# A change to a kernel

A Trainium2 kernel in Tile. Each change is traced through the code before it is run; then its result is given, and at the end why.

## The inputs

From the reference program:

~~~python
D_MODEL = 1024
BATCH = 1
SEQ = 256
DEPTH = 2
GRID_W = 64
CTX_LEN = 256
EPS = 1e-6
N_HEADS = 8
HEAD_DIM = 64
V_DIM = 2 * HEAD_DIM
QK_W = N_HEADS * 2 * HEAD_DIM
ATTN_W = N_HEADS * V_DIM
ROPE_HALF = HEAD_DIM // 2
ROPE_BASE = 10000.0
Q_BLOCK = 128
POOL_SIZES = (2, 4, 8, 16)
N_POOL_GROUPS = 4
POOL_W = D_MODEL
POOL_G = POOL_W // N_POOL_GROUPS
CONV_W = D_MODEL
CONV_K = 3
N_BRANCH = 3
N_MOD = 6
N_KEYS = 128
N_EXPERTS = N_KEYS * N_KEYS
PEER_HEADS = 8
PEER_TOPK = 16
PEER_QDIM = 256
PEER_HALF = PEER_QDIM // 2
PEER_CHUNK = 128
Q_OFF = 0
K_OFF = Q_OFF + QK_W
V_OFF = K_OFF + QK_W
POOL_OFF = V_OFF + ATTN_W
CIN_OFF = POOL_OFF + POOL_W
CB_OFF = CIN_OFF + CONV_W
CC_OFF = CB_OFF + CONV_W
GATE_OFF = CC_OFF + CONV_W
IN_W = GATE_OFF + N_BRANCH * D_MODEL
PLE_DIM = 256
MIX_WIDTH = D_MODEL
RET_HEAD_DIM = 128
RET_HEADS = (MIX_WIDTH // 2) // RET_HEAD_DIM
RET_WIDTH = RET_HEADS * RET_HEAD_DIM
MOBA_HEAD_DIM = 128
MOBA_WIDTH = MOBA_HEADS * MOBA_HEAD_DIM
def setup_inputs(seed=0):
    out = dict(first_inputs(seed))
    for name, value in second_inputs(seed + 1).items():
        if name != "x":
            out[name + "_2"] = value
    return out
def setup_inputs(seed=0):
    import zlib
    import numpy as np
    out = dict(_drawn_inputs(seed))
    spreads = {}
    factors = {'q_norm_g': 5.734,
     'k_norm_g': 5.631,
     'lam_vecs': 2.861,
     'attn_norm_g': 4.069,
     'pool_scale': 3.441,
     'norm_g_2': 2.954,
     'ret_norm_g_2': 6.261,
     'q_norm_g_2': 8.0,
     'k_norm_g_2': 8.0,
     'ple_norm_g_2': 15.82}
    for name, (base, spread) in spreads.items():
        noise = np.random.default_rng([zlib.crc32(name.encode()), seed]).standard_normal(out[name].shape)
        drawn = base * np.exp(spread * noise) if base else spread * noise
        out[name] = __import__('jax').numpy.asarray(drawn.astype(out[name].dtype))
    for name, factor in factors.items():
        out[name] = (out[name] * factor).astype(out[name].dtype)
    return out
~~~

## The kernel

This version passes the check below. Parts that the changes do not touch are left out, as marked.

~~~python
import math
from contextlib import ExitStack, contextmanager
from itertools import chain, islice
import numpy as np
import concourse.bass as bass
import concourse.tile as tile
from concourse import mybir
from concourse.masks import make_identity
F32 = mybir.dt.float32
F32R = mybir.dt.float32r
F16 = mybir.dt.float16
I32 = mybir.dt.int32
# ... lines 13 to 16 left out
PSUM = bass.MemoryType.PSUM
DRAM = bass.MemoryType.DRAM
P = 128
D = 1024
KD = 8
# ... lines 22 to 24 left out
NH = 8
# ... lines 26 to 47 left out
def _layout(a):
# ... lines 49 to 74 left out
    for l in range(DEPTH):
# ... lines 76 to 79 left out
        conv = np.stack([ch(cin), ch(cb), ch(cv)], axis=1).reshape(24, P, 1024)
        wide = np.stack([_narrow(k), _narrow(q), _narrow(v)], axis=1).reshape(12, P, 2048)
        co = np.stack([ch(g2), ch(a["conv_out_w"][l])], axis=1).reshape(16, P, 1024)
        mix = np.concatenate([np.stack([ch(g1), ch(pool)], axis=1).reshape(16, P, 1024), ch(g0)], axis=0)
        pw = np.stack([_chunks(a["pool_w"][l, g]) for g in range(4)], axis=0).reshape(8, P, 256)
        pw = pw.transpose(1, 0, 2).reshape(1, P, 2048)
        o[f"wa{l}"] = np.concatenate([
            _pairs(conv), _pairs(co), wide, pw, _pairs(mix), _pairs(ch(a["w_out"][l])),
            _pairs(ch(a["peer_wq"][l]))], axis=0)
        o[f"keys{l}"] = a["peer_keys"][l].transpose(3, 0, 1, 2).reshape(P, 16 * P)
# ... lines 90 to 97 left out
        wp = _chunks(a["w_ple_2"][l]).transpose(1, 0, 2).reshape(1, P, 2048)
        o[f"wb{l}"] = np.concatenate([
            wp, wide, _pairs(zs), _pairs(ch(a["w_out_2"][l])), _pairs(ch(a["w_ple_gate_2"][l]))], axis=0)
        o[f"p{l}"] = a["p_2"][l, 0].T.reshape(2, P, 256).transpose(1, 0, 2)
    starts = np.concatenate([[0], np.cumsum(SPANS)[:-1]])
    sel = np.stack([starts, np.diff(starts, prepend=0), np.arange(TOPK)])
# ... lines 104 to 106 left out
    ang = np.concatenate([(i // 64).astype(f)[:, None] * inv, (i % 64).astype(f)[:, None] * inv], axis=1)
    r1 = np.stack([np.cos(ang), np.sin(ang)], axis=1).astype(f)
    o["rope1"] = r1.reshape(2, P, 64).transpose(1, 0, 2)
    inv = (10000.0 ** (-np.arange(64, dtype=f) / 64)).astype(f)
    ang = i.astype(f)[:, None] * inv
    r2 = np.stack([np.cos(ang), np.sin(ang)], axis=1).astype(f)
    o["rope2"] = r2.reshape(2, P, 128).transpose(1, 0, 2)
    ic = np.zeros((4, 256), f)
    for g, wn in enumerate(POOL_SIZES):
        lo = wn // 2
        ic[g] = 1.0 / (np.clip(i + wn - lo, 0, 256) - np.clip(i - lo, 0, 256))
# ... lines 118 to 129 left out
    return {k: np.ascontiguousarray(v, dtype=f) for k, v in o.items()}
def weaver(main, n, fill, m):
    done = 0.0
    fill = iter(fill)
    for i, _ in enumerate(islice(main, n)):
        yield 0
        while done * n < (i + 1) * m:
            size = next(fill, None)
            if size is None:
                break
            done += size
            yield size
    yield from fill
def weave(main, n, fill, m):
    for _ in weaver(main, n, fill, m):
        pass
class Prog:
# ... lines 147 to 157 stand in the diff
    def wload(self, src, kind="u"):
        nc = self.nc
        raw = self.wp.tile([P, 2048], F32, tag="wraw", name="wraw", bufs=self.nraw)
        nc.sync.dma_start(raw, src)
        n = self.nunit[kind]
        out = []
        for j in range(2):
            r = raw[:, j * 1024:(j + 1) * 1024]
            hi = self.wq[kind].tile([P, 1024], F32R, tag=kind + "hi", name=kind + "hi", bufs=n)
            lo = self.wq[kind].tile([P, 1024], F32R, tag=kind + "lo", name=kind + "lo", bufs=n)
            nc.scalar.activation(hi, r, AF.Copy)
# ... lines 169 to 174 stand in the diff
    def piece(self, name, n):
        return self.ready.pop((name, n), None) or self.wload(self.g[name][n])
    def units(self, name, first, count):
        for n in range(count):
            yield from self.piece(name, first + n)
    def mm3(self, ps, terms):
        nc = self.nc
        n = len(terms)
        for i, (lh, ll, rh, rl) in enumerate(terms):
            nc.tensor.matmul(ps, lh, rh, start=(i == 0), stop=False)
            nc.tensor.matmul(ps, lh, rl, start=False, stop=False)
            nc.tensor.matmul(ps, ll, rh, start=False, stop=(i == n - 1))
    def chunk_mm(self, unit, xh, xl, t0, t1, nk=KD, koff=0):
        ps = self.pm.tile([P, 512], F32, tag="mm", name="ps_mm")
        wh, wl = unit
        o = ps[:, :t1 - t0]
        self.mm3(o, [(wh[:, k * P:(k + 1) * P], wl[:, k * P:(k + 1) * P],
                      xh[:, koff + k, t0:t1], xl[:, koff + k, t0:t1]) for k in range(nk)])
        return o
    def chunks_mm(self, units, xh, xl, t0, t1, ks=range(KD), pss=None):
        pss = pss or [self.pm.tile([P, 512], F32, tag="mm", name="ps_mm") for _ in units]
        for n, k in enumerate(ks):
            for ps, (wh, wl) in zip(pss, units):
# ... lines 198 to 201 left out
    def split(self, hi, lo, src, dve=False):
        nc = self.nc
        if dve:
            nc.vector.tensor_copy(hi, src)
        else:
            nc.scalar.activation(hi, src, AF.Copy)
        nc.vector.tensor_tensor(lo, src, hi.bitcast(F32), op=ALU.subtract)
    def sumsq(self, T):
        return {"T": T, "acc": None, "last": []}
    def sumsq_add(self, st, src, k, gather="pool"):
        nc, T = self.nc, st["T"]
        gather = {"pool": nc.gpsimd, "dve": nc.vector, None: None}[gather]
        sq = self.sp.tile([P, 512], F32, tag="t2k", name="sq")
        nc.scalar.activation(sq[:, :T], src, AF.Square)
        if gather is None:
            st["last"].append(sq)
# ... lines 218 to 225 left out
        eng.tensor_tensor(st["acc"][:, :T], st["acc"][:, :T], sq[:, :T], op=ALU.add)
    def rstd(self, st, pool=None):
        nc, T = self.nc, st["T"]
        nt = T // P
        if pool:
            src, tag, bufs = pool
            new = lambda shape, t, nm: src.tile(shape, F32, tag=tag, name=nm, bufs=bufs)
        else:
            new = lambda shape, t, nm: self.pn.tile(shape, F32, tag=t, name=nm)
        r = self.tp.tile([P, 4], F32, tag="s8", name="rst")
        n = len(st["last"])
        if n == 1:
            ps = new([P, 4], "ss0", "ps_ss")
            pss = [ps[:, tt:tt + 1] for tt in range(nt)]
        else:
            pss = [new([P, 4], f"ss{tt}", "ps_ss")[:, 0:1] for tt in range(nt)]
        for i, sq in enumerate(st["last"]):
            for tt in range(nt):
                nc.tensor.matmul(pss[tt], sq[:, tt * P:(tt + 1) * P], self.mean, start=(i == 0), stop=(i == n - 1))
        if n == 1:
            nc.vector.tensor_scalar(r[:, :nt], ps[:, :nt], EPS, None, op0=ALU.add)
        else:
            for tt in range(nt):
                nc.vector.tensor_scalar(r[:, tt:tt + 1], pss[tt], EPS, None, op0=ALU.add)
        nc.gpsimd.tensor_tensor(r[:, :nt], r[:, :nt], self.mhalf[:, :nt], op=ALU.pow)
        y = new([P, 512], "y", "ps_y")
        for tt in range(nt):
            nc.tensor.matmul(y[:, tt * P:(tt + 1) * P], r[:, tt:tt + 1].to_broadcast([P, P]), self.ident, start=True, stop=True)
        return y[:, :T]
    def norm_split(self, h, st, scale, shift, segs, pool=None, out=None, first=0):
        nc = self.nc
        y = self.rstd(st, pool)
        xh, xl = out or [self.xp.tile([P, KD, 512], F32R, tag=nm, name=nm) for nm in ("xh", "xl")]
        for k in range(KD):
            n1 = self.sp.tile([P, 512], F32, tag="t2k", name="n1")
            for s, t0, t1 in segs:
                t = slice(t0, t1)
                yt = y[:, t0 - first:t1 - first]
                if scale is None:
# ... lines 265 to 277 left out
        xh = self.xp.tile([P, KD, 512], F32R, tag="xh", name="xh")
        xl = self.xp.tile([P, KD, 512], F32R, tag="xl", name="xl")
# ... lines 280 to 289 left out
    def normps(self, bufs=1):
        with self.tc.tile_pool(name="pn", bufs=bufs, space=PSUM, reuse_waits="tile") as self.pn:
# ... lines 292 to 296 left out
    def consts(self, tmp, first):
        nc, g, cp = self.nc, self.g, self.cp
        def load(name, shape, pool=cp):
# ... lines 300 to 306 left out
        self.ident = cp.tile([P, P], F32, name="ident", tag="ident")
# ... lines 308 to 325 left out
        nc.scalar.activation(self.sc, cc, AF.Tanh, scale=0.5)
# ... lines 327 to 330 left out
        self.half = {}
        for l in range(DEPTH):
            hc = cp.tile([P, 24], F32, name=f"hconv{l}", tag=f"hconv{l}")
            nc.vector.tensor_scalar(hc, self.col["conv", l], 0.5, None, op0=ALU.mult)
            self.half["conv", l] = hc
            hp = cp.tile([P, 8], F32, name=f"hpsc{l}", tag=f"hpsc{l}")
# ... lines 337 to 340 left out
            nc.vector.tensor_scalar(ha, self.col["ang", l], 0.5 * (1.0 - lam_init), None, op0=ALU.mult)
# ... lines 342 to 351 left out
            for i in range(2):
                nc.vector.tensor_tensor(t[:, :64], lv[:, 128 * i:128 * i + 64], lv[:, 128 * i + 64:128 * i + 128], op=ALU.mult)
                nc.vector.tensor_reduce(dots[:, i:i + 1], t[:, :64], axis=AX.X, op=ALU.add)
            nc.scalar.activation(dots, dots, AF.Exp)
            lam = cp.tile([P, 1], F32, name=f"lam{l}", tag=f"lam{l}")
            nc.vector.tensor_scalar(lam, dots[:, 0:1], dots[:, 1:2], lam_init, op0=ALU.subtract, op1=ALU.add)
            self.half["lam", l] = lam
    def ropes(self, l, mp):
# ... lines 360 to 365 left out
        for i, nm in enumerate("qk"):
            gr = self.gain[nm] = rows[:, i * 64:(i + 1) * 64]
            c_ = mp.tile([P, 2, 64], F32, tag=f"rc{nm}", name=f"rc{nm}")
            s_ = mp.tile([P, 2, 64], F32, tag=f"rs{nm}", name=f"rs{nm}")
            bc = lambda ap: ap[:, None, :].to_broadcast([P, 2, 32])
# ... lines 371 to 375 left out
            self.rope[nm] = c_, s_
    def modulation(self, l, pairs, raws=None, pool=None, bufs=3):
        nc, g = self.nc, self.g
        for m2 in pairs:
            ps = self.pm.tile([P, 512], F32, tag="mm", name="ps_mod")
            for k in range(KD):
                src = g["wmod"][l, m2 * KD + k]
                if raws:
                    raw = raws.pop(0)
                elif pool:
                    raw = pool.tile([P, 2048], F32, tag="mraw", name="mraw", bufs=bufs)
                    nc.sync.dma_start(raw, src)
                else:
                    raw = self.wp.tile([P, 2048], F32, tag="wraw", name="wraw_m", bufs=self.nraw)
                    nc.sync.dma_start(raw, src)
                for c in range(4):
                    nc.tensor.matmul(ps[32 * c:32 * c + 32, :], self.sc[:, k, :], raw[:, c * 512:(c + 1) * 512],
                                     start=(k == 0), stop=(k == KD - 1), tile_position=(0, 32 * c))
                if k < KD - 1:
                    yield 0.18
            sb = self.sp.tile([P, 512], F32, tag="t2k", name="modsb")
            nc.scalar.activation(sb, ps, AF.Copy)
# ... lines 398 to 401 left out
            for m in (2 * m2, 2 * m2 + 1):
                mod = self.mod[:, l, m]
                b = self.col["bmod", l][:, m * 8:(m + 1) * 8]
                nc.vector.tensor_tensor(mod.rearrange("p (i j) s -> p i j s", i=2), pp[:, :, m % 2].rearrange("p j i s -> p i j s"),
                                        b.rearrange("p (i j) -> p i j", i=2)[:, :, :, None].to_broadcast([P, 2, 4, 2]), op=ALU.add)
                if m in (1, 4):
                    gn = self.col["n1" if m == 1 else "n2", l]
                    nc.vector.tensor_scalar(mod, mod, 1.0, None, op0=ALU.add)
                    nc.vector.tensor_tensor(mod, mod, gn[:, :, None].to_broadcast([P, KD, 2]), op=ALU.mult)
            yield 0.3
    def conv(self, l, xh, xl, yh, yl, mp, T):
        nc, g = self.nc, self.g
        ns = T // 256
        w = g[f"wa{l}"]
        tap = self.half["conv", l]
        it = self.units(f"wa{l}", 0, 12)
        for c in range(8):
            if c == 0:
                pin, pb, pc = [ps[:, :T] for ps in self.chunks_mm([next(it) for _ in range(3)], xh, xl, 0, T)]
            else:
                pin = self.chunk_mm(next(it), xh, xl, 0, T)
                yield 1
                pb = self.chunk_mm(next(it), xh, xl, 0, T)
                yield 1
                pc = self.chunk_mm(next(it), xh, xl, 0, T)
            cs = self.sp.tile([P, 512], F32, tag="t2k", name="cs")
            nc.scalar.activation(cs[:, :T], pc, AF.Copy)
            u = mp.tile([P, ns, 258], F32, tag="upad", name="upad", bufs=1)
            nc.gpsimd.memset(u[:, :ns, 0:1], 0.0)
            nc.gpsimd.memset(u[:, :ns, 257:258], 0.0)
            v3 = lambda ap: ap.rearrange("p (s t) -> p s t", s=ns)
            nc.vector.tensor_tensor(u[:, :ns, 1:257], v3(cs[:, :T]), v3(pin), op=ALU.mult)
            y = self.sp.tile([P, 512], F32, tag="t2k", name="yc")
            yv = v3(y[:, :T])
            nc.vector.tensor_scalar(yv, u[:, :ns, 0:256], tap[:, c:c + 1], None, op0=ALU.mult)
            for i in (1, 2):
                nc.vector.scalar_tensor_tensor(yv, u[:, :ns, i:i + 256], tap[:, i * 8 + c:i * 8 + c + 1], yv,
                                               op0=ALU.mult, op1=ALU.add)
# ... lines 440 to 446 stand in the diff
            pg = self.chunk_mm(next(it), xh, xl, 0, T)
            th = self.sp.tile([P, 512], F32, tag="t2k", name="th2")
# ... lines 449 to 456 stand in the diff
            pss = [self.pm.tile([P, 512], F32, tag="mm", name="ps_wide") for tt in tts]
            for k in range(KD):
                wh, wl = parts[k // 2]
                s = slice((k % 2) * 512, (k % 2 + 1) * 512)
                for tt, ps in zip(tts, pss):
                    t = slice(tt * P, (tt + 1) * P)
                    for i, (a, b) in enumerate(((xh, wh), (xh, wl), (xl, wh))):
                        self.nc.tensor.matmul(ps, a[:, k, t], b[:, s], start=(k == 0 and i == 0), stop=(k == KD - 1 and i == 2))
            yield from zip(tts, pss)
            return
        for tt in tts:
            ps = self.pm.tile([P, 512], F32, tag="mm", name="ps_wide")
            terms = []
            for k in range(KD):
                wh, wl = parts[k // 2]
                s = slice((k % 2) * 512, (k % 2 + 1) * 512)
                terms.append((xh[:, k, tt * P:(tt + 1) * P], xl[:, k, tt * P:(tt + 1) * P], wh[:, s], wl[:, s]))
            self.mm3(ps, terms)
            yield tt, ps
    def qk_head(self, l, nm, ps, t2):
        nc = self.nc
        sq = self.sp.tile([P, 512], F32, tag="t2k", name="qsq")
        nc.scalar.activation(sq, ps, AF.Square)
        ss = self.tp.tile([P, 8], F32, tag="s8", name="qss")
        nc.vector.tensor_reduce(ss, sq.rearrange("p (a b) -> p a b", b=64), axis=AX.X, op=ALU.add)
        rs = self.tp.tile([P, 8], F32, tag="s8", name="qrs")
        self.small_rstd(rs, ss, 64, 8)
        xr = self.sp.tile([P, 512], F32, tag="t2k", name="qxr")
        v3 = lambda ap: ap.rearrange("p (a b) -> p a b", b=64)
        v4 = lambda ap: ap.rearrange("p (t a b) -> p t a b", t=2, b=64)
        nc.vector.tensor_tensor(v3(xr), v3(ps), rs[:, :, None].to_broadcast([P, 8, 64]), op=ALU.mult)
        if t2 >= 1:
            gr = self.gain[nm]
            nc.gpsimd.tensor_tensor(v3(xr), v3(xr), gr[:, None, :].to_broadcast([P, 8, 64]), op=ALU.mult)
            return xr
        o = self.sp.tile([P, 512], F32, tag="t2k", name="qo")
        tm = self.sp.tile([P, 512], F32, tag="t2k", name="qtm")
        c_, s_ = self.rope[nm]
        nc.gpsimd.tensor_tensor(v4(o), v4(xr), c_[:, :, None, :].to_broadcast([P, 2, 4, 64]), op=ALU.mult)
        for a in range(2):
            nc.vector.tensor_tensor(v4(tm)[:, :, :, 32 * a:32 * a + 32], v4(xr)[:, :, :, 32 - 32 * a:64 - 32 * a],
                                    s_[:, :, None, 32 * a:32 * a + 32].to_broadcast([P, 2, 4, 32]), op=ALU.mult)
        nc.vector.tensor_tensor(o, o, tm, op=ALU.add)
        return o
    def narrow_mm(self, piece, xh, xl, t2):
        ps = self.pm.tile([P, 512], F32, tag="mm", name="ps_nar")
        for j in range(2):
            t = slice((2 * t2 + j) * P, (2 * t2 + j + 1) * P)
            terms = []
            for k in range(KD):
                wh, wl = piece[k // 4]
                s = slice((k % 4) * 256, (k % 4 + 1) * 256)
                terms.append((xh[:, k, t], xl[:, k, t], wh[:, s], wl[:, s]))
            self.mm3(ps[:, j * 256:(j + 1) * 256], terms)
        return ps
# ... lines 512 to 548 stand in the diff
        lam = self.half["lam", l]
# ... lines 550 to 566 stand in the diff
            mx = self.tp.tile([P, 2], F32, tag="s2", name="mx")
# ... lines 568 to 574 stand in the diff
                ei = self.sp.tile([P, 512], F32, tag="t2k", name="ei")
                nc.scalar.activation(ei[:, :nk], ss[i][:, :nk], AF.Exp, bias=mx[:, i:i + 1], scale=scale, accum_out=sm[:, i:i + 1])
                e.append(ei)
            nc.vector.reciprocal(sm, sm)
            nc.vector.tensor_tensor(sm[:, 1:2], sm[:, 1:2], lam, op=ALU.mult)
# ... lines 580 to 585 stand in the diff
            pt = self.pt.tile([P, 4, P], F32, tag="tr", name="ps_at")
            for j in range(n4):
                nc.tensor.transpose(pt[:, j, :], e[:, j * P:(j + 1) * P], self.ident)
            aTs[n] = self.sp.tile([P, 4, P], F32, tag="t2k", name="aT")
            nc.scalar.activation(aTs[n][:, :n4, :], pt[:, :n4, :], AF.Copy)
        def values(n):
            h, tt = items[n]
            V, k0 = qkvs[h // 2][2], es.pop(n)[1]
            n4 = (512 - k0) // P
            aT = aTs.pop(n)
            pv = self.pt.tile([P, P], F32, tag="tr", name="ps_pv")
            for j in range(n4):
                nc.tensor.matmul(pv, aT[:, j, :], V[:, k0 // P + j, (h % 2) * P:(h % 2 + 1) * P], start=(j == 0), stop=(j == n4 - 1))
            junk = self.tp.tile([P, P], F32, tag="s128", name="junk", bufs=4)
            s1 = self.tp.tile([P, 1], F32, tag="s2", name="os")
            nc.scalar.activation(junk, pv, AF.Square, accum_out=s1)
# ... lines 602 to 608 stand in the diff
            if n < N:
                scores(n)
            yield
            if 1 <= n <= N:
                values(n - 1)
            if n >= 2:
                h, tt = items[n - 2]
# ... lines 616 to 626 stand in the diff
        ns = T // 256
        qts = list(range(T // P))
# ... lines 629 to 635 stand in the diff
            self.mp = E(tc.tile_pool(name=f"att{l}", bufs=1, reuse_waits="tile"))
# ... lines 637 to 647 stand in the diff
                conv = self.conv(l, xh, xl, yh, yl, mp, T)
                next(conv)
                if late:
                    late()
                self.ropes(l, self.mp)
# ... lines 653 to 683 stand in the diff
                nc.sync.dma_start(invcnt, g["invcnt"][:, gi, :])
                pwr = self.sp.tile([P, 512], F32, tag="t2k", name="pwr")
                nc.sync.dma_start(pwr, w[32][:, gi * 512:(gi + 1) * 512])
                pwh = mp.tile([P, 512], F32R, tag="pwh", name="pwh")
                pwl = mp.tile([P, 512], F32R, tag="pwl", name="pwl")
                self.split(pwh, pwl, pwr)
            th1 = mp.tile([P, T], F32, tag="th", name="th1", bufs=2)
            nc.scalar.activation(th1, pg, AF.Tanh, scale=0.5)
            yield 1
            pu = self.chunk_mm(next(it), xh, xl, 0, T)
# ... lines 694 to 700 left out
            nc.scalar.activation(u[:, :, 8:264], v3(pu), AF.Copy)
            cur, n, step = u, 272, 1
            for r in range(gi + 1):
                n -= step
                nx = mp.tile([P, ns, 272], F32, tag=f"pw{r % 2}", name=f"pw{r % 2}", bufs=1)
                nc.vector.tensor_tensor(nx[:, :, :n], cur[:, :, :n], cur[:, :, step:step + n], op=ALU.add)
                cur, step = nx, step * 2
            o0 = 8 - POOL_SIZES[gi] // 2
            pool = self.sp.tile([P, 512], F32, tag="t2k", name="pooled")
            nc.gpsimd.tensor_tensor(v3(pool[:, :T]), cur[:, :, o0:o0 + 256],
                                    invcnt[:, None, :].to_broadcast([P, ns, 256]), op=ALU.mult)
            nc.vector.tensor_tensor(v3(pool[:, :T]), v3(pool[:, :T]), u[:, :, 8:264], op=ALU.subtract)
            self.split(ph[:, h % 2, :T], pl[:, h % 2, :T], pool[:, :T])
# ... lines 714 to 731 stand in the diff
            c = 2 * gi + j
# ... lines 733 to 741 stand in the diff
        sts = [self.sumsq(256) for _ in segs]
        def add(c, ps, n, t0, t1):
            self.residual(l, 2, c, hT, ps, t0, t1)
            for i, (a, b) in enumerate(segs):
                if t0 <= a and b <= t1:
                    self.sumsq_add(sts[i], hT[:, c, a:b], c)
        with ExitStack() as cx:
            mp = cx.enter_context(self.tc.tile_pool(name=f"mp4{l}", bufs=1, reuse_waits="tile"))
            self.pn = cx.enter_context(self.tc.tile_pool(name=f"pn{l}", bufs=1, space=PSUM, reuse_waits="tile"))
            mh = mp.tile([P, KD, T], F32R, tag="mh", name="mh")
            ml = mp.tile([P, KD, T], F32R, tag="ml", name="ml")
            for k in range(KD):
                self.split(mh[:, k, :T], ml[:, k, :T], merged[:, k, :T])
            it = self.units(f"wa{l}", 45, 4)
            first = self.chunks_mm([next(it) for _ in range(3)], mh, ml, 0, T)
            whole = KD if T == 256 else 6
            for c in range(whole):
                add(c, first.pop(0) if first else self.chunk_mm(next(it), mh, ml, 0, T), 0, 0, T)
            ends = [next(it) for _ in range(whole, KD)]
            xn = None
            for i, (t0, t1) in enumerate(segs):
                for c, unit in zip(range(whole, KD), ends):
                    add(c, self.chunk_mm(unit, mh, ml, t0, t1), i, t0, t1)
                if i == 0:
                    self.preload(f"wa{l}", range(49, 51))
                xn = self.norm_split(hT, sts[i], lambda k, s: self.mod[:, l, 4, k, s:s + 1],
                                     lambda k, s: self.mod[:, l, 3, k, s:s + 1], [(i, t0, t1)], out=xn, first=t0)
        self.dump(f"h{l}m", hT)
        return xn
    def residual(self, l, m, c, hT, ps, t0, t1):
        for s in range(t0 // 256, t1 // 256):
            t = slice(s * 256, (s + 1) * 256)
            self.nc.vector.scalar_tensor_tensor(hT[:, c, t], ps[:, s * 256 - t0:(s + 1) * 256 - t0], self.mod[:, l, m, c, s:s + 1],
                                                hT[:, c, t], op0=ALU.mult, op1=ALU.add)
    def peer(self, l, hT, T, xh, xl):
# ... lines 777 to 782 left out
        with ExitStack() as cx:
            E = cx.enter_context
            self.hsp = E(tc.tile_pool(name=f"hs{l}", bufs=2, reuse_waits="tile"))
            with ExitStack() as c:
                gp = c.enter_context(tc.tile_pool(name=f"picks{l}", bufs=1, reuse_waits="tile"))
                self.pa = c.enter_context(tc.tile_pool(name=f"psc{l}", bufs=2, space=PSUM, reuse_waits="tile"))
                self.pt = c.enter_context(tc.tile_pool(name=f"pg{l}", bufs=3, space=PSUM, reuse_waits="tile"))
                picks = [gp.tile([P, T], F16, tag=f"pk{i}", name=f"pk{i}") for i in range(4)]
                lead = self.lead(l, xh, xl, T, hd)
                pay = {"q": 0.0, "r": PAY[l][0], "g": PAY[l][1]}
                due = done = 0
                for kind in chain(self.select(l, xh, xl, T, gp, picks), self.expand(l, T, picks, gd)):
                    due += pay[kind]
                    while done < due and next(lead, lead) is not lead:
                        done += 1
                for _ in lead:
                    pass
                if f"route{l}" in self.dbg:
                    for i in range(4):
                        t = self.sp.tile([P, T], F32, tag="t2k", name="dbgt")
                        nc.vector.tensor_copy(t, picks[i])
                        nc.sync.dma_start(self.dbg[f"route{l}"][:, i, :T], t)
            with ExitStack() as c:
                self.pp = c.enter_context(tc.tile_pool(name=f"peerv{l}", bufs=1, reuse_waits="tile"))
                self.wq["v"] = c.enter_context(tc.tile_pool(name=f"wv{l}", bufs=1, reuse_waits="tile"))
# ... lines 808 to 811 left out
                while lead or rest:
                    for src in (rest, lead):
                        if src:
                            jobs += src.pop(0)
                keep = None
                if T == 256:
                    zero = self.sp.tile([P, 512], F32R, tag="t2k", name="zero")
                    nc.vector.tensor_scalar(zero, self.ident[:, None, :].to_broadcast([P, 4, P]), 0.0, None, op0=ALU.mult)
# ... lines 820 to 823 left out
                mods = self.modulation(1, range(3)) if l == 0 else iter(())
                for n in range(64):
                    if n % 2 == 0 and n > 1:
                        next(mods, None)
# ... lines 828 to 861 left out
    def values(self, l, job, hT, T, keep, last=False, part=None, st=None):
# ... lines 863 to 887 left out
    def select(self, l, xh, xl, T, gp, picks):
        nc, g = self.nc, self.g
        nt = T // P
        with self.tc.tile_pool(name=f"select{l}", bufs=1, reuse_waits="tile") as kp:
            keys = kp.tile([P, 16, P], F32, tag="keys", name="keys")
# ... lines 893 to 897 left out
                t = self.sp.tile([P, 256], F32, tag="t2k", name="selr")
# ... lines 899 to 902 left out
            it = self.units(f"wa{l}", 49, 8)
# ... lines 904 to 907 left out
                sc = self.sp.tile([P, 4, P], F32, tag="t2k", name="sc_sb")
# ... lines 909 to 920 left out
                qt = self.sp.tile([P, 512], F32, tag="t2k", name="qt")
# ... lines 922 to 929 left out
    def route(self, l, tt, S, I, picks, kp):
# ... lines 931 to 947 left out
        ps = kp.tile([P, 8, 16], U32, tag="psn", name="psn")
# ... lines 949 to 979 left out
        pt = self.pt.tile([P, 3, P], F32, tag="tr", name="ps_rt")
        for i, src in enumerate((d[1], d[2], te)):
# ... lines 982 to 992 left out
    def expand(self, l, T, picks, gd):
        nc = self.nc
        i1, i2, gh, gl = picks
        with self.tc.tile_pool(name=f"expand{l}", bufs=1, reuse_waits="tile") as kp:
# ... lines 997 to 1000 left out
            for n in range(T // 8 + 1):
# ... lines 1002 to 1012 left out
                if now:
# ... lines 1014 to 1017 left out
                    for t4 in range(2):
                        pg = self.pt.tile([P, 4, P], F32, tag="tr", name="ps_g")
# ... lines 1020 to 1051 left out
    def second(self, l, hT, st):
        nc, g, tc = self.nc, self.g, self.tc
        T = 256
# ... lines 1055 to 1059 left out
        with ExitStack() as c:
            mp = c.enter_context(tc.tile_pool(name=f"sb{l}", bufs=1, reuse_waits="tile"))
            self.pa = c.enter_context(tc.tile_pool(name=f"pa_s{l}", bufs=2, space=PSUM, reuse_waits="tile"))
            self.pt = c.enter_context(tc.tile_pool(name=f"pt_s{l}", bufs=2, space=PSUM, reuse_waits="tile"))
            self.po = c.enter_context(tc.tile_pool(name=f"po_s{l}", bufs=1, space=PSUM, reuse_waits="tile"))
# ... lines 1065 to 1073 left out
            mask = self.sp.tile([P, 2, 256], F32, tag="t2k", name="mask")
# ... lines 1075 to 1086 left out
            fill = chain(islice(zm, 1), islice(proj, 2), islice(zm, 1), islice(proj, 2), islice(zm, 1), islice(proj, 2), zm)
            weave(self.attention2(b, mh, ml), 20, fill, 16)
            fill = chain(self.zgate(l, range(4, 8), xh, xl, b), self.ple(l, eT, mp))
# ... lines 1090 to 1092 left out
            it = self.units(f"wb{l}", 17, 4)
# ... lines 1094 to 1102 left out
            it = self.units(f"wb{l}", 21, 4)
            first = [ps[:, :T] for ps in self.chunks_mm([next(it) for _ in range(3)], xh, xl, 0, T)]
            for k in range(KD):
                ps = first.pop(0) if first else self.chunk_mm(next(it), xh, xl, 0, T)
                th = self.sp.tile([P, 512], F32, tag="t2k", name="thg")
# ... lines 1108 to 1118 left out
        T = 256
        pt_ = self.sp.tile([P, 2, T], F32, tag="t2k", name="pT")
# ... lines 1121 to 1135 left out
    def zgate(self, l, heads, xh, xl, b):
        it = self.units(f"wb{l}", 13 + heads[0] // 2, 2)
# ... lines 1138 to 1142 left out
    def qkv2(self, l, br, xh, xl, mp, b):
# ... lines 1144 to 1146 left out
        late = []
        def turn(o, dst, tt):
            pt = self.pt.tile([P, 4, P], F32, tag="tr", name="ps_t2")
            for j in range(4):
                nc.tensor.transpose(pt[:, j, :], o[:, j * P:(j + 1) * P], self.ident)
            nc.scalar.activation(dst[:, :, tt * P:(tt + 1) * P], pt, AF.Copy)
        for qi, nm in enumerate("qkv"):
# ... lines 1154 to 1159 left out
            for tt, ps in self.wide_mm(f"wb{l}", first, xh, xl, range(2), outer=(first == 1)):
# ... lines 1161 to 1166 left out
                o = self.sp.tile([P, 512], F32, tag="t2k", name="o2")
                if br == "m":
                    ss = self.tp.tile([P, 4], F32, tag="s8", name="ss2")
                    junk = self.sp.tile([P, 512], F32, tag="t2k", name="junk2")
# ... lines 1171 to 1176 left out
                else:
                    tm = self.sp.tile([P, 512], F32, tag="t2k", name="tm2")
# ... lines 1179 to 1182 left out
                    t1, t2 = v3(tm)[:, :, 0:64], v3(tm)[:, :, 64:128]
# ... lines 1184 to 1191 left out
    def attention2(self, b, mh, ml):
        nc = self.nc
        scale = 128 ** -0.5
        items = [(h, tt) for h in range(4) for tt in range(2)]
        es, aTs, ons, po = {}, {}, {}, None
        def scores(n):
            h, tt = items[n]
            nk = (tt + 1) * P
            ps = self.pa.tile([P, 512], F32, tag="at", name="ps_s2")
            nc.tensor.matmul(ps[:, :nk], b["qm"][:, h, tt * P:(tt + 1) * P], b["km"][:, h, :nk], start=True, stop=True)
            s = self.sp.tile([P, 512], F32, tag="t2k", name="s2")
# ... lines 1203 to 1208 left out
        def turn(n):
            tt = items[n][1]
            pt = self.pt.tile([P, 4, P], F32, tag="tr", name="ps_at2")
            for j in range(tt + 1):
                nc.tensor.transpose(pt[:, j, :], es[n][0][:, j * P:(j + 1) * P], self.ident)
            aTs[n] = self.sp.tile([P, 4, P], F32, tag="t2k", name="aT2")
            nc.scalar.activation(aTs[n][:, :tt + 1, :], pt[:, :tt + 1, :], AF.Copy)
# ... lines 1216 to 1218 left out
            pv = self.pt.tile([P, P], F32, tag="tr", name="ps_pv2")
# ... lines 1220 to 1223 left out
        for n in range(10):
# ... lines 1225 to 1231 left out
            if n >= 2:
                h, tt = items[n - 2]
                if tt == 0:
                    po = self.po.tile([P, 512], F32, tag="ot", name="ps_o2")
# ... lines 1236 to 1238 left out
                    m = self.sp.tile([P, 512], F32, tag="t2k", name="mm2")
# ... lines 1240 to 1242 left out
    def retention2(self, l, b, mh, ml):
        nc = self.nc
        sTs, ons = {}, {}
        for n in range(6):
# ... lines 1247 to 1249 left out
                sT = self.sp.tile([P, 512], F32, tag="t2k", name="sT")
# ... lines 1251 to 1256 left out
            if 0 <= h < 4:
                assert 4 + h in b["done"]
                po = self.po.tile([P, 512], F32, tag="ot", name="ps_o3")
                for tt in range(2):
                    nc.tensor.transpose(po[:, tt * P:(tt + 1) * P], ons.pop((h, tt)), self.ident)
                m = self.sp.tile([P, 512], F32, tag="t2k", name="mr2")
# ... lines 1263 to 1272 left out
                    pv = self.pt.tile([P, P], F32, tag="tr", name="ps_pv3")
# ... lines 1274 to 1288 left out
        nc.scalar.activation(out, pz, AF.Tanh, scale=0.5)
        nc.vector.scalar_tensor_tensor(out, out, 1.0, pz, op0=ALU.add, op1=ALU.mult)
    def run(self, stages=99):
        nc, tc, g = self.nc, self.tc, self.g
        with ExitStack() as ctx:
            E = ctx.enter_context
            self.cp = E(tc.tile_pool(name="consts", bufs=1))
            self.wp = E(tc.tile_pool(name="weights", bufs=2))
            self.xp = E(tc.tile_pool(name="xn", bufs=1))
            self.sp = E(tc.tile_pool(name="work", bufs=8))
            self.tp = E(tc.tile_pool(name="tiny", bufs=6))
# ... lines 1300 to 1306 left out
            with tc.tile_pool(name="setup", bufs=1, side="right", reuse_waits="tile") as tmp, self.normps():
# ... lines 1308 to 1325 left out
            for l in range(DEPTH):
# ... lines 1327 to 1329 left out
                late = None
                if l:
                    xh, xl = st[0]
                    late = lambda: self.norm_split(hT, st[1], self.scale(l), self.shift(l), [(1, 256, 512)],
                                                   pool=(self.pa, "at", 2), out=(xh, xl), first=256)
                with tc.tile_pool(name=f"mix{l}", bufs=1, reuse_waits="tile") as self.mp:
                    merged = self.mixer(l, xh, xl, T, late)
                    if l == 0:
                        hp = E(tc.tile_pool(name="resid", bufs=1, side="right", reuse_waits="tile"))
# ... lines 1339 to 1364 left out
~~~

## The check

Each version is built for the chip and then run in the instruction-level simulator with its race detector on. The run must end, and the outputs must be finite and agree with the reference within bounds. A version can fail by a data race, a semaphore race, a deadlock, NaN or inf, wrong values, a read of memory that it has not written, or a refusal by the build. The simulator fills memory that was never written with NaN and refuses most reads of bytes that still belong to an earlier tile. Tile gives a tile its slot at its first write; tiles of one tag take their slots in the order in which the code first writes them, while other ready work may be reordered; a deadlock over slots is found when the kernel is built. The race detector takes semaphore waits and drains, with what follows from them, as order. Queue order serves between TensorE's matmuls and transposes, except in the row-tile case below; on another engine it does not order a compute instruction's write after an earlier compute instruction's read, whatever the distance. It also counts as data races, when nothing orders them, two engines on one PSUM bank and 32-partition quadrant, reads included; two matmuls from different row tiles of one tiling mode into one bank and quadrant; and two Pool instructions in which different Q7 cores both read or both write the same 16 partitions, the cores being counted from each operand's start partition. A wait on an engine's compute instruction covers its earlier compute instructions. Most reads of SBUF or PSUM bytes last written under another tensor's name are refused, padding included.

## Change 1, to the kernel above

~~~diff
--- before.py
+++ after.py
@@ -147,11 +147,6 @@
     def __init__(self, nc, tc, g, dbg=None):
         self.nc, self.tc, self.g = nc, tc, g
         self.dbg = dbg or {}
-    def dumpqkv(self, l, h, Q, KT, V):
-        nt = Q.shape[1]
-        self.dump(f"Q{l}_{h}", Q)
-        self.dump(f"K{l}_{h}", KT)
-        self.dump(f"V{l}_{h}", V)
     def dump(self, name, ap):
         if name in self.dbg:
             self.nc.sync.dma_start(self.dbg[name], ap)
@@ -169,6 +164,14 @@
             nc.vector.tensor_tensor(lo, r, hi.bitcast(F32), op=ALU.subtract)
             out.append((hi, lo))
         return out
+    def wload1(self, src):
+        nc = self.nc
+        raw = self.wp.tile([P, 2048], F32, tag="wraw", name="wraw", bufs=self.nraw)
+        nc.sync.dma_start(raw[:, :1024], src)
+        hi = self.wp.tile([P, 1024], F32R, tag="uhi", name="uhi", bufs=self.nunit["u"])
+        lo = self.wp.tile([P, 1024], F32R, tag="ulo", name="ulo", bufs=self.nunit["u"])
+        self.split(hi, lo, raw[:, :1024])
+        return hi, lo
     def preload(self, name, pieces):
         for n in pieces:
             self.ready[name, n] = self.wload(self.g[name][n])
@@ -440,7 +443,7 @@
             nc.vector.tensor_tensor(y[:, :T], y[:, :T], pb, op=ALU.mult)
             self.split(yh[:, c, :T], yl[:, c, :T], y[:, :T])
             yield 1
-    def conv_out(self, l, xh, xl, yh, yl, merged, T):
+    def conv_out(self, l, xh, xl, yh, yl, T):
         nc = self.nc
         it = self.units(f"wa{l}", 12, 8)
         for c in range(8):
@@ -449,8 +452,18 @@
             nc.scalar.activation(th[:, :T], pg, AF.Tanh, scale=0.5)
             yield 1
             po = self.chunk_mm(next(it), yh, yl, 0, T)
-            nc.vector.scalar_tensor_tensor(merged[:, c, :T], th[:, :T], 1.0, po, op0=ALU.add, op1=ALU.mult)
+            nc.vector.tensor_scalar(th[:, :T], th[:, :T], 1.0, None, op0=ALU.add)
+            self.add_merged(c, po, th[:, :T])
             yield 1
+    def add_merged(self, c, a, b):
+        nc = self.nc
+        if c not in self.begun:
+            self.begun.add(c)
+            nc.vector.tensor_tensor(self.merged[:, c], a, b, op=ALU.mult)
+            return
+        t = self.sp.tile([P, 512], F32, tag="t2k", name="mt")[:, :a.shape[-1]]
+        nc.vector.tensor_tensor(t, a, b, op=ALU.mult)
+        nc.gpsimd.tensor_tensor(self.merged[:, c], self.merged[:, c], t, op=ALU.add)
     def wide_mm(self, w, first, xh, xl, tts, outer=False):
         parts = self.piece(w, first) + self.piece(w, first + 1)
         if outer:
@@ -512,37 +525,57 @@
     def qkv(self, l, hp, xh, xl, T, out):
         nc = self.nc
         w = self.g[f"wa{l}"]
-        KT = self.mp.tile([P, 2, 512], F32, tag="KT", name="KT", bufs=2)
-        Q = self.mp.tile([P, T // P, 256], F32, tag="Q", name="Q", bufs=2)
+        Q = self.mp.tile([P, 2, 2, T], F32R, tag="Q", name="Q", bufs=2)
         V = self.mp.tile([P, 4, 256], F32, tag="V", name="V", bufs=2)
-        out[hp] = (Q, KT, V)
-        pk = self.wload(w[20 + 3 * hp])
+        out[hp] = (Q, [], V)
         late = []
-        def keys(t2, o):
+        def turn(o):
             pt = self.pt.tile([P, 4, P], F32, tag="tr", name="ps_kt")
             for j in range(4):
                 nc.tensor.transpose(pt[:, j, :], o[:, j * P:(j + 1) * P], self.ident)
-            nc.scalar.activation(KT[:, :, t2 * 256:(t2 + 1) * 256].rearrange("p h (t k) -> p t h k", t=2),
-                                 pt.rearrange("p (t h) k -> p t h k", t=2), AF.Copy)
-        for t2 in range(2):
-            late.append((t2, self.qk_head(l, "k", self.narrow_mm(pk, xh, xl, t2), t2)))
-            yield 512 // T
-        pk = self.wload(w[21 + 3 * hp])
-        for t2 in range(T // 256):
-            o = self.qk_head(l, "q", self.narrow_mm(pk, xh, xl, t2), t2)
-            if late:
-                keys(*late.pop(0))
-            nc.scalar.activation(Q[:, 2 * t2:2 * t2 + 2, :].rearrange("p a b -> p (a b)"), o, AF.Copy)
-            yield 512 // T
-        pk = self.wload(w[22 + 3 * hp])
-        for t2 in range(2):
-            ps = self.narrow_mm(pk, xh, xl, t2)
-            if late:
-                keys(*late.pop(0))
-            nc.scalar.activation(V[:, 2 * t2:2 * t2 + 2, :].rearrange("p a b -> p (a b)"), ps, AF.Copy)
-            yield 512 // T
-        self.dumpqkv(l, 2 * hp, Q, KT, V)
-    def attention(self, l, qkvs, qts, aoT):
+            return pt.rearrange("p (t h) k -> p h t k", t=2)
+        def keys(t2, i, o):
+            pt = turn(o)
+            for h in range(2):
+                if len(out[hp][1]) == h:
+                    nk = 3 if T == 512 else 4
+                    assert 2 * hp + h - nk < 0 or 2 * hp + h - nk in self.scored, (l, hp, h)
+                    out[hp][1].append(self.mp.tile([P, 2, 2, 512], F32R, tag="K", name="K", bufs=nk))
+                hi, lo = (out[hp][1][h][:, i, n, t2 * 256:(t2 + 1) * 256].rearrange("p (t k) -> p t k", t=2) for n in range(2))
+                self.split(hi, lo, pt[:, h])
+        def queries(t2, i, o):
+            q = Q[:, :, i, t2 * 256:(t2 + 1) * 256].rearrange("p h (t k) -> p h t k", t=2)
+            nc.scalar.activation(q, turn(o), AF.Copy)
+        def stack(nm, o, i):
+            d = self.sp.tile([P, 512], F32, tag="t2k", name="twice")
+            d4 = d.rearrange("p (a n b) -> p a n b", n=2, b=64)
+            src = o.rearrange("p (a i b) -> p a i b", i=2, b=64)[:, :, i]
+            if nm == "k":
+                nc.scalar.activation(d4, src[:, :, None, :].to_broadcast([P, 4, 2, 64]), AF.Copy)
+            else:
+                nc.scalar.activation(d4[:, :, 0].bitcast(F32R), src, AF.Copy)
+                nc.vector.tensor_tensor(d4[:, :, 1], src, d4[:, :, 0], op=ALU.subtract)
+            return d
+        def flush(n):
+            for _ in range(min(n, len(late))):
+                f, *a = late.pop(0)
+                f(*a)
+        step = 512 // T
+        order = "kqv" if hp == 0 else "vqk"
+        for nm in order:
+            pk = self.wload(w[20 + 3 * hp + "kqv".index(nm)])
+            for t2 in range(T // 256 if nm == "q" else 2):
+                ps = self.narrow_mm(pk, xh, xl, t2)
+                flush(2)
+                if nm == "v":
+                    nc.scalar.activation(V[:, 2 * t2:2 * t2 + 2, :].rearrange("p a b -> p (a b)"), ps, AF.Copy)
+                else:
+                    o = self.qk_head(l, nm, ps, t2)
+                    late += [(queries if nm == "q" else keys, t2, i, stack(nm, o, i)) for i in range(2)]
+                yield step
+        flush(4)
+        self.whole.add(hp)
+    def attention(self, l, qkvs, qts, xh, xl, T):
         nc = self.nc
         nt = len(qts)
         scale = 64 ** -0.5
@@ -550,17 +583,10 @@
         items = [(h, tt) for h in range(NH) for tt in qts]
         N = len(items)
         es, aTs, ons, po = {}, {}, {}, None
-        def prepare(h):
-            Q = qkvs[h // 2][0]
-            pq = self.pt.tile([P, 4, P], F32, tag="tr", name="ps_qt")
-            for tt in qts:
-                nc.tensor.transpose(pq[:, tt, :], Q[:, tt, (h % 2) * P:(h % 2 + 1) * P], self.ident)
-            qp = self.qpad[h % 2]
-            nc.scalar.activation(qp[0:64, 0, :nt * P], pq[0:64, :nt, :].rearrange("p a b -> p (a b)"), AF.Copy)
-            nc.scalar.activation(qp[64:128, 1, :nt * P], pq[64:128, :nt, :].rearrange("p a b -> p (a b)"), AF.Copy)
         def scores(n):
             h, tt = items[n]
-            KT, qp = qkvs[h // 2][1], self.qpad[h % 2]
+            Q, K = qkvs[h // 2][0], qkvs[h // 2][1][h % 2]
+            assert h // 2 in self.whole
             k0 = 0 if tt < 2 else 256
             nk = 512 - k0
             ss = [self.pa.tile([P, 512], F32, tag="at", name=f"ps_s{i}") for i in range(2)]
@@ -568,7 +594,8 @@
             sm = self.tp.tile([P, 2], F32, tag="s2", name="sm")
             e = []
             for i in range(2):
-                nc.tensor.matmul(ss[i][:, :nk], qp[:, i, tt * P:(tt + 1) * P], KT[:, h % 2, k0:512], start=True, stop=True)
+                for n2 in range(2):
+                    nc.tensor.matmul(ss[i][:, :nk], Q[:, h % 2, i, tt * P:(tt + 1) * P], K[:, i, n2, k0:512], start=(n2 == 0), stop=(n2 == 1))
                 nc.vector.tensor_reduce(mx[:, i:i + 1], ss[i][:, :nk], axis=AX.X, op=ALU.max, negate=True)
             nc.vector.tensor_scalar(mx, mx, scale, None, op0=ALU.mult)
             for i in range(2):
@@ -580,6 +607,8 @@
             nc.vector.tensor_scalar(e[1][:, :nk], e[1][:, :nk], sm[:, 1:2], None, op0=ALU.mult)
             nc.vector.scalar_tensor_tensor(e[0][:, :nk], e[0][:, :nk], sm[:, 0:1], e[1][:, :nk], op0=ALU.mult, op1=ALU.subtract)
             es[n] = e[0], k0
+            if tt == nt - 1:
+                self.scored.add(h)
         def turn(n):
             e, k0 = es[n]
             n4 = (512 - k0) // P
@@ -602,7 +631,12 @@
             self.small_rstd(s1, s1, 128, 1)
             ons[n] = self.tp.tile([P, P], F32, tag="s128", name="on", bufs=4)
             nc.vector.tensor_scalar(ons[n], pv, s1, None, op0=ALU.mult)
-        prepare(0)
+        def gate(h):
+            pg = self.chunk_mm(self.wload1(self.g[f"wa{l}"][41 + h // 2, :, (h % 2) * 1024:(h % 2 + 1) * 1024]), xh, xl, 0, T)
+            th = self.mp.tile([P, T], F32, tag="th0", name="th0")
+            nc.scalar.activation(th, pg, AF.Tanh, scale=0.5)
+            nc.vector.tensor_scalar(th, th, 1.0, self.half["ang", l], op0=ALU.add, op1=ALU.mult)
+            return th
         for n in range(N + 2):
             if 1 <= n <= N:
                 turn(n - 1)
@@ -616,11 +650,11 @@
                 if tt == 0:
                     po = self.po.tile([P, 512], F32, tag="ot", name="ps_ot")
                 nc.tensor.transpose(po[:, tt * P:(tt + 1) * P], ons.pop(n - 2), self.ident)
+                if tt == 0:
+                    th = gate(h)
                 if tt == nt - 1:
-                    nc.scalar.activation(aoT[:, h, :], po[:, :nt * P], AF.Copy, scale=self.half["ang", l])
+                    self.add_merged(h, po[:, :nt * P], th)
                     self.done.add(h)
-            if n + 1 < N and items[n + 1][1] == 0:
-                prepare(items[n + 1][0])
             yield
     def mixer(self, l, xh, xl, T, late):
         nc, g, tc = self.nc, self.g, self.tc
@@ -629,7 +663,7 @@
         w = g[f"wa{l}"]
         v3 = lambda ap: ap.rearrange("p (s t) -> p s t", s=ns)
         merged = self.mp.tile([P, KD, T], F32, tag="merged", name="merged")
-        aoT = self.mp.tile([P, NH, T], F32, tag="aoT", name="aoT")
+        self.merged, self.begun = merged, set()
         with ExitStack() as cx:
             E = cx.enter_context
             outer = self.mp
@@ -637,11 +671,7 @@
             self.pa = E(tc.tile_pool(name=f"pa{l}", bufs=2, space=PSUM, reuse_waits="tile"))
             self.pt = E(tc.tile_pool(name=f"pt{l}", bufs=2, space=PSUM, reuse_waits="tile"))
             self.po = E(tc.tile_pool(name=f"po{l}", bufs=1, space=PSUM, reuse_waits="tile"))
-            self.qpad = [self.mp.tile([P, 2, T], F32, tag=f"qpad{i}", name=f"qpad{i}") for i in range(2)]
-            for i in range(2):
-                nc.gpsimd.memset(self.qpad[i][64:128, 0, :], 0.0)
-                nc.gpsimd.memset(self.qpad[i][0:64, 1, :], 0.0)
-            qkvs, self.done = {}, set()
+            qkvs, self.done, self.scored, self.whole = {}, set(), set(), set()
             with tc.tile_pool(name=f"conv{l}", bufs=1, reuse_waits="tile") as mp:
                 yh = mp.tile([P, KD, T], F32R, tag="yh", name="yh")
                 yl = mp.tile([P, KD, T], F32R, tag="yl", name="yl")
@@ -653,31 +683,31 @@
                 for _ in self.qkv(l, 0, xh, xl, T, qkvs):
                     pass
                 fill = chain(islice(conv, 6), self.qkv(l, 1, xh, xl, T, qkvs), islice(conv, 12),
-                             self.qkv(l, 2, xh, xl, T, qkvs), conv, self.conv_out(l, xh, xl, yh, yl, merged, T))
-                att = self.attention(l, qkvs, qts, aoT)
+                             self.qkv(l, 2, xh, xl, T, qkvs), conv, self.conv_out(l, xh, xl, yh, yl, T))
+                att = self.attention(l, qkvs, qts, xh, xl, T)
                 qs = 6 if l == 0 else 10
-                weave(att, 40 if l == 0 else 18, fill, 21 + 16 + 2 * qs)
+                weave(att, 40 if l == 0 else 16, fill, 21 + 16 + 2 * qs)
             self.dump(f"conv{l}", merged)
             with tc.tile_pool(name=f"pool{l}", bufs=1, reuse_waits="tile") as mp:
-                mix = self.gate_pool(l, xh, xl, aoT, merged, mp, T)
+                mix = self.gate_pool(l, xh, xl, mp, T)
                 mods = self.modulation(0, [1, 2], pool=mp, bufs=1) if l == 0 else iter(())
-                fill = chain(self.qkv(l, 3, xh, xl, T, qkvs), weaver(mods, 16, mix, 24))
-                weave(att, 28 if l == 0 else 18, fill, 20 + qs)
+                fill = chain(self.qkv(l, 3, xh, xl, T, qkvs), weaver(mods, 16, mix, 17))
+                weave(att, 28 if l == 0 else 20, fill, 17 + qs)
             self.mp = outer
         self.dump(f"merged{l}", merged)
         return merged
-    def gate_pool(self, l, xh, xl, aoT, merged, mp, T):
+    def gate_pool(self, l, xh, xl, mp, T):
         nc, g = self.nc, self.g
         ns = T // 256
         w = g[f"wa{l}"]
         v3 = lambda ap: ap.rearrange("p (s t) -> p s t", s=ns)
-        it = self.units(f"wa{l}", 33, 12)
+        it = self.units(f"wa{l}", 33, 8)
         late = None
         for h in range(NH):
             gi = h // 2
             pg = self.chunk_mm(next(it), xh, xl, 0, T)
             if late:
-                self.pool_out(l, late, merged, mp, T)
+                self.pool_out(l, late, T)
                 late = None
             if h % 2 == 0:
                 invcnt = mp.tile([P, 256], F32, tag="invcnt", name="invcnt")
@@ -714,18 +744,9 @@
             yield 1
             if h % 2 == 1:
                 late = (gi, ph, pl, thp, th1, pwh, pwl)
-        for h in range(NH):
-            pg = self.chunk_mm(next(it), xh, xl, 0, T)
-            if late:
-                self.pool_out(l, late, merged, mp, T)
-                late = None
-            assert h in self.done
-            th0 = self.sp.tile([P, 512], F32, tag="t2k", name="th0")
-            nc.scalar.activation(th0[:, :T], pg, AF.Tanh, scale=0.5)
-            nc.vector.scalar_tensor_tensor(th0[:, :T], th0[:, :T], 1.0, aoT[:, h, :], op0=ALU.add, op1=ALU.mult)
-            nc.gpsimd.tensor_tensor(merged[:, h, :T], merged[:, h, :T], th0[:, :T], op=ALU.add)
-            yield 1
-    def pool_out(self, l, late, merged, mp, T):
+        yield 0.5
+        self.pool_out(l, late, T)
+    def pool_out(self, l, late, T):
         nc = self.nc
         gi, ph, pl, th0, th1, pwh, pwl = late
         for j, th in enumerate((th0, th1)):
@@ -733,9 +754,7 @@
             s = slice(j * 256, (j + 1) * 256)
             py = self.chunk_mm((pwh[:, s], pwl[:, s]), ph, pl, 0, T, nk=2)
             nc.vector.tensor_scalar(th, th, 1.0, self.half["psc", l][:, c:c + 1], op0=ALU.add, op1=ALU.mult)
-            tm = self.sp.tile([P, 512], F32, tag="t2k", name="ptm")
-            nc.vector.tensor_tensor(tm[:, :T], th, py, op=ALU.mult)
-            nc.gpsimd.tensor_tensor(merged[:, c, :T], merged[:, c, :T], tm[:, :T], op=ALU.add)
+            self.add_merged(c, py, th)
     def mixer_out(self, l, merged, hT, T):
         nc, w = self.nc, self.g[f"wa{l}"]
         segs = [(s * 256, (s + 1) * 256) for s in range(T // 256)]
~~~

### Trace

1. The hunks, in order.
- `dumpqkv` is removed (debug output only).
- `wload1` is new: one half-piece into tags `wraw`, `uhi`, `ulo`.
- `conv_out` and the new `add_merged`: the first product writes `merged[:, c]`, later ones are added on Pool through a `t2k` tile.
- `qkv`: Q becomes `[P,2,2,T]` F32R with bufs 2; K is one `[P,2,2,512]` F32R tile per head with 3 or 4 slots; V is unchanged; the order is `vqk` after pair 0.
- `attention`: `prepare` and `qpad` go, scores take two matmuls, and `gate` is added with `th0` (one slot).
- `mixer`: `aoT` and the memsets go, and the weave counts change.
- `gate_pool` and `pool_out`: the g0 loop goes, 8 pieces are read, and the last `pool_out` follows `yield 0.5`.

2. `wload1` reads `wa[41 + h // 2]`, half `h % 2`. In `_layout` the pieces count conv 12, co 8, wide 12, pw 1, so mix starts at 33. Sixteen g1/pool units fill 33 to 40, and g0 fills 41 to 44. `w_out` at 45 agrees with `units(..., 45, 4)`. Only `raw[:, :1024]` is written and only that is read. Whether `wq["u"]` is `self.wp` stands in left-out lines.

3. Is the score algebra right? Columns of `o` are (token tile, head, i, 64). `stack` makes blocks a = (tile, head), each 128 wide as (n, b). For q, n=0 is the rounded value and n=1 the remainder; for k both halves are the same. After `turn`, partitions are n*64+b and the view `p h t k` selects head and tile. K is then split into hi and lo. The two matmuls give (qhi+qlo)·Khi + (qhi+qlo)·Klo, the full product. `start=(n2 == 0)` opens each group, and each group has its own `at` tile. Q and K are F32R on both sides, written by ACT or DVE as F32R. Operands: `split` on `pt[:, h]` gives DVE one PSUM and one SBUF input, which the Trainium skill's PSUM page allows. No fault.

4. Are Q and K fully written before being read? K gets t2=0 and 1 for both i and both n. Q gets `T // 256` values of t2, both heads in each `queries` call. `flush(4)` clears the rest before `self.whole.add(hp)`, which `scores` asserts.

5. Do the build-time asserts hold? Attention yields twice an iteration: step 2n holds `scores(n)`, step 2n+1 holds `values(n-1)`. Layer 0 has 34 iterations, 68 = 40+28 steps; layer 1 has 18, 36 = 16+20.
- Layer 0, rate 49/40 = 1.225. Pair 1's K tiles are created in fill item 12, taken after step 8 (9*1.225 = 11.025 > 11). Index 3 needs head 0, scored at step 6. `whole` gets 1 after step 9; head 2 starts at step 16.
- Pair 2's K comes in item 30, after step 23; it needs heads 1 and 2, the latter scored at step 22. `whole` gets 2 after step 24; head 4 starts at step 32.
- Second weave, 23/28: pair 3's K needs heads 3 and 4, scored at steps 30 and 38. `whole` gets 3 after j=7 (6.571 > 6), global step 47; head 6 starts at step 48. Tight, but held.
- Layer 1, rate 57/16 = 3.5625: pair 1 is whole by step 4, needed at 8. Pair 2's K comes after step 10 and needs head 1 from step 6. Second weave 1.35: pair 3's K after j=5 (step 21) needs head 3 from step 14; whole after step 23, needed at 24.
Every assert passes.

6. V and Q have two slots and no assert. Layer 0: pair 2's V is first written after step 19, and pair 0's last read, `values(7)`, is step 17. Layer 1: pair 2's V comes at done = 28, after step 7 (28.5), but `values(3)`, which still reads pair 0's V, is step 9. Does that deadlock?

7. Following it: the V copy must wait for `values(3)`. Held meanwhile are `mm` tiles: one from V t2=0, one from V t2=1, and q's after step 8 (32 < 32.06). `chunks_mm` takes three at once, so three slots exist; pa, pt and po hold five of eight banks. `values(3)` needs `aT(3)`, a `tr` tile and the old V, and no `mm` slot. `turn(3)` is in step 8, and its `t2k` write precedes q's tiles in code order, so a held q cannot block it. No `tr` tile lies in the fill between, as `late` is empty. The gate of step 9 comes after `values(3)` in code. The wait is therefore one-way: other ready work proceeds and the old V is released. Pair 3 repeats it: V after step 16, `values(7)` at step 17, with `turn(7)` already in step 16. Q: pair 2's first write in layer 1 follows `scores(3)` at step 6; in layer 0 it follows step 14. No cycle.

8. Does `gate` starve `mm`? `conv` holds `pin` and `pb` across yields; the gate takes the third slot and frees it at its tanh. That tanh writes `th0`, whose previous reader, `add_merged` at tt = nt-1, is earlier in code. `pc` then gets the slot. `islice(conv, 6)` and 12 are multiples of three yields, so qkv never runs beside held `pin`/`pb`. Weight units: one pending in conv, two in qkv, one in the gate, four in all; the opening three-unit `chunks_mm` already loads two pieces, four units. Closed.

9. `t2k` has 8 slots. Live across yields: two `twice`, one `e`, one `aT`; new scores add two. `flush(2)` precedes the next `qk_head`, so the two `twice` tiles go before its tiles arrive. It fits.

10. `add_merged`: each first writer covers all T columns, so `begun` guards unwritten reads. DVE reads one PSUM operand (`po` or `py`); Pool reads only SBUF. The gate gives (tanh+1)*0.5(1-lam_init)*ang times `po`, as the removed `aoT` scale did. Products commute; only the sum order changes.

11. Do all generators finish? `mods` has 2*8 = 16 yields; `mix` has 16 plus 0.5. `weaver` resumes it past `yield 0.5`, so the last `pool_out` runs inside the pool's `with`.

12. Space: layer 0 gains Q 8, K 16, th0 2 and loses qpad 8, aoT 16, net +2 KiB. Layer 1 gains about 17 KiB, but its conv and merged tiles are half size. The total cannot be formed from the printed lines.

13. No fault was met. The riskiest new access is the early V write of layer 1; it closes because `turn(n - 1)` stands in the step before, and `values(n - 1)` ahead of `gate`. Residual risk lies in space and the left-out pool lines. The forecast is a pass.

Verdict before the run: it passes the check (chance of passing: 76 in 100).

### Result

The version passed the check.

## Why change 1 passed

A near version read memory that it had not written, or went out of bounds:

~~~text
RuntimeError: Attempt to read data for sbuf tensor K_23509 (id: 2716) accessed memory that's potentially conflicting with
  - K_21179 (line 543, 
~~~

From that version to this one:

~~~diff
--- before.py
+++ after.py
@@ -575,4 +575,5 @@
                 yield step
         flush(4)
+        self.whole.add(hp)
     def attention(self, l, qkvs, qts, xh, xl, T):
         nc = self.nc
@@ -586,4 +587,5 @@
             h, tt = items[n]
             Q, K = qkvs[h // 2][0], qkvs[h // 2][1][h % 2]
+            assert h // 2 in self.whole
             k0 = 0 if tt < 2 else 256
             nk = 512 - k0
@@ -670,5 +672,5 @@
             self.pt = E(tc.tile_pool(name=f"pt{l}", bufs=2, space=PSUM, reuse_waits="tile"))
             self.po = E(tc.tile_pool(name=f"po{l}", bufs=1, space=PSUM, reuse_waits="tile"))
-            qkvs, self.done, self.scored = {}, set(), set()
+            qkvs, self.done, self.scored, self.whole = {}, set(), set(), set()
             with tc.tile_pool(name=f"conv{l}", bufs=1, reuse_waits="tile") as mp:
                 yh = mp.tile([P, KD, T], F32R, tag="yh", name="yh")
@@ -685,5 +687,5 @@
                 att = self.attention(l, qkvs, qts, xh, xl, T)
                 qs = 6 if l == 0 else 10
-                weave(att, 40 if l == 0 else 18, fill, 21 + 16 + 2 * qs)
+                weave(att, 40 if l == 0 else 16, fill, 21 + 16 + 2 * qs)
             self.dump(f"conv{l}", merged)
             with tc.tile_pool(name=f"pool{l}", bufs=1, reuse_waits="tile") as mp:
@@ -691,5 +693,5 @@
                 mods = self.modulation(0, [1, 2], pool=mp, bufs=1) if l == 0 else iter(())
                 fill = chain(self.qkv(l, 3, xh, xl, T, qkvs), weaver(mods, 16, mix, 17))
-                weave(att, 28 if l == 0 else 18, fill, 20 + qs)
+                weave(att, 28 if l == 0 else 20, fill, 17 + qs)
             self.mp = outer
         self.dump(f"merged{l}", merged)
~~~

Tile orders accesses as the code writes them, so a score written before the last `keys` call reads K bytes that still belong to the slot's earlier tile. `flush(4)`, which writes the second half of K, runs only when the weave asks for the item after a pair's last yield.

The tightest place is pair 3. In layer 1, `weave(att, 16 ...)` leaves steps 16 to 35 for the second weave. With 27 units over 20 steps, `flush(4)` runs once 10 < 1.35(j+1), at j=7, which is after step 23. `scores(12)`, the first of head 6, is step 24. Layer 0 is as close: after step 47 against step 48.

The near version used 18 steps, then 30 units over 18. After global step 23 the weave had 10 units done against exactly 10 due, and its test is a strict less-than. So `flush(4)` came after step 24, while `scores(12)` in step 24 read all 512 columns of K. The message names two K tiles in conflict, which fits. It names neither layer nor head, so layer 1, head 6 is likely, by this count.

The deciding rule is the check's refusal of bytes that belong to an earlier tile. The 16 and 20 step counts keep it. The new `assert h // 2 in self.whole` moves nothing; it would stop tracing if the order slipped.

On a chip. No chip run of this version is shown, and a pass in the simulator leaves that open.

The trace in hindsight. The forecast was right. Step 5 decided it: layer 1's pair 3 is whole after step 23 and needed at step 24, the margin that the near version missed by one step. Step 13 ranks the early V write as riskiest, although the near run failed on K. Step 9's list of tiles live across yields omits `th` of `conv_out`, which is not live beside the `twice` tiles. The pass settles for the simulator the doubts over V slots, `mm` slots and space. Step 8 rested on a count of `mm` slots inferred from `chunks_mm` and on unit counts whose settings are left out; step 12's total and `wq["u"]` in step 2 also rested on left-out lines.

To carry over. When woven generators produce and consume a tile, compute the step at which the producer's last deferred write is traced, including exact ties in the weave's test, and compare it with the consumer's first read for every layer and pair.
